# A change to a kernel

A Trainium2 kernel in raw Bass. Each change is traced through the code before it is run; then its result is given, and at the end why.

## The inputs

From the reference program:

~~~python
D_MODEL = 1024
BATCH = 1
SEQ = 256
DEPTH = 2
MEM_LEN = 256
RNN_WIDTH = D_MODEL
RNN_BLOCKS = 4
RNN_BLOCK = RNN_WIDTH // RNN_BLOCKS
CONV_WIDTH = 4
LRU_C = 8.0
HEAD_DIM = 64
N_Q_HEADS = D_MODEL // HEAD_DIM
N_KV_HEADS = 2
GROUP = N_Q_HEADS // N_KV_HEADS
ATTN_WIDTH = N_Q_HEADS * HEAD_DIM
KV_WIDTH = N_KV_HEADS * HEAD_DIM
WINDOW = 128
BLOCK = 128
ROPE_THETA = 500000.0
ROT_DIM = HEAD_DIM // 4
IN_COLS = 2 * RNN_WIDTH + ATTN_WIDTH + 2 * KV_WIDTH + 2 * D_MODEL
CROSS_HEADS = 4
CROSS_HEAD_DIM = D_MODEL // CROSS_HEADS
CROSS_WIDTH = CROSS_HEADS * CROSS_HEAD_DIM
D_FF = -(-8 * D_MODEL // (3 * 256)) * 256
LN_EPS = 1e-5
DEEPNORM_ALPHA = (2 * DEPTH) ** 0.25
DEEPNORM_BETA = (8 * DEPTH) ** -0.25
NEG_INF = -1e30
DEPTH_2 = 1
GRID_W = 64
CTX_LEN = 256
MIX_W = D_MODEL
NA_HEADS = 8
NA_HEAD_DIM = 64
NA_W = NA_HEADS * NA_HEAD_DIM
NA_KH = 8
NA_KW = 16
SGU_GROUPS = 8
SGU_W = MIX_W - NA_W
SGU_GROUP_DIM = SGU_W // SGU_GROUPS
SGU_CHUNK = 128
N_GROUPS = 4
def setup_inputs(seed=0):
    out = dict(first_inputs(seed))
    for name, value in second_inputs(seed + 1).items():
        if name != "x":
            out[name + "_2"] = value
    return out
def setup_inputs(seed=0):
    import zlib
    import numpy as np
    out = dict(_drawn_inputs(seed))
    spreads = {}
    factors = {'conv_b': 6.834,
     'b_rg': 42.13,
     'b_ig': 28.933,
     'sinks': 8.0,
     'q_gain_2': 8.0,
     'k_gain_2': 8.0,
     'rpb_2': 8.0,
     'sgu_ln_2': 200.0,
     'sgu_b_2': 200.0,
     'out_gain_2': 70.4,
     'rg_b_2': 200.0,
     're_b_2': 200.0,
     'rg_w_2': 5.676,
     're_w_2': 6.408,
     'w1_2': 4.788,
     'w3_2': 4.336,
     'w2_2': 4.396}
    for name, (base, spread) in spreads.items():
        noise = np.random.default_rng([zlib.crc32(name.encode()), seed]).standard_normal(out[name].shape)
        drawn = base * np.exp(spread * noise) if base else spread * noise
        out[name] = __import__('jax').numpy.asarray(drawn.astype(out[name].dtype))
    for name, factor in factors.items():
        out[name] = (out[name] * factor).astype(out[name].dtype)
    return out
~~~

## The kernel

This version passes the check below. Parts that the changes do not touch are left out, as marked.

~~~python
from contextlib import ExitStack
import numpy as np
import concourse.bass as bass
from concourse import mybir
F = mybir.dt.float32
R = mybir.dt.float32r
ALU = mybir.AluOpType
ACT = mybir.ActivationFunctionType
AX = mybir.AxisListType
S = 256
D = 1024
DEPTH = 2
# ... lines 13 to 23 left out
def stream_plan():
    plan = []
    def wide(name, l, col, rows=1024):
        for r in range(0, rows, 512):
            plan.append((name, l, r, 512, ((col, 512),)))
    def mlp(a, a2, b, l, n, split):
        def up(c):
            e, j = (l, c) if split is None else (c // split, c % split)
            for r in (0, 512):
                plan.append((a, e, r, 512, ((j * 256, 256), (a2, j * 256, 256))))
        def down(c):
            e, j = (l, c) if split is None else (c // split, c % split)
            plan.append((b, e, j * 256, 256, ((0, 1024),)))
        for c in range(n):
            up(c)
            if split is None and c:
                down(c - 1)
            if split and c % 2:
                down(c - 1)
                down(c)
        if split is None:
            down(n - 1)
# ... lines 46 to 48 left out
    for l in range(DEPTH):
        for c in range(6):
            wide("w_in", l, c * 512)
        plan.append(("w_in", l, 0, 1024, ((3072, 256),)))
        plan.append(("w_rg", l, 0, 1024, ((0, 256),)))
        plan.append(("w_ig", l, 0, 1024, ((0, 256),)))
# ... lines 55 to 76 left out
    for c in range(2):
        wide("w_out_2", 0, c * 512)
# ... lines 79 to 82 left out
class Queue:
    def __init__(self, sem):
        self.sem, self.n, self.items, self.seen = sem, 0, [], {}
    def wait(self, tokens):
        for t in tokens:
# ... lines 88 to 93 left out
            if self.seen.get(id(sem), 0) < value:
                self.seen[id(sem)] = value
                self.items.append(lambda e, sem=sem, value=value: e.wait_ge(sem, value))
    def put(self, fn, waits, inc=True):
        self.wait(waits)
        if inc:
            self.n += 1
            sem = self.sem
            self.items.append(lambda e: fn(e).then_inc(sem, 1))
            return (sem, self.n)
        self.items.append(fn)
# ... lines 105 to 107 left out
def build(nc, ins, outs):
    ctx = ExitStack()
    with ctx:
# ... lines 111 to 117 left out
        h = sb("h", [128, 2, D])
        P0 = [sb(f"P0{k}", [128, 8, S], R) for k in "hl"]
        P1 = [sb(f"P1{k}", [128, 8, S], R) for k in "hl"]
        memT = sb("memT", [128, 8, S])
        arena = sb("arena", [128, 6144])
        lnb = sb("lnb", [128, 2, D])
# ... lines 124 to 141 left out
        PE, AC, VE, GP = (Queue(sem(n)) for n in ("s_pe", "s_act", "s_dve", "s_pool"))
# ... lines 143 to 145 left out
        def arr(off, *shape):
            n = 1
            for x in shape:
                n *= x
            v = tail[:, off - 6144:off - 6144 + n] if off >= 6144 else arena[:, off:off + n]
            if len(shape) == 2:
                v = v.rearrange("p (a b) -> p a b", a=shape[0])
            if len(shape) == 3:
                v = v.rearrange("p (a b c) -> p a b c", a=shape[0], b=shape[1])
            return v
# ... lines 156 to 160 left out
        def act(out, in_, func, *w, bias=0.0, scale=1.0, acc=None):
            if acc is None:
                return AC.put(lambda e: e.activation(out, in_, func, bias=bias, scale=scale), w)
            return AC.put(lambda e: e.activation(out, in_, func, bias=bias, scale=scale, accum_out=acc), w)
# ... lines 165 to 185 left out
        def load(dst, src, *w, s=None):
            q = sem(s)
            SP.wait(w)
            SP.items.append(lambda e: e.dma_start(dst, src).then_inc(q, 16))
# ... lines 190 to 200 left out
        def split(pair, src, *w, free=None, mul=None):
            hi, lo = pair
            a = act(hi, src, ACT.Copy, list(w), free, scale=1.0 if mul is None else mul)
# ... lines 204 to 211 left out
        for n, u in enumerate(plan):
            if u[0] not in WHOLE:
                split_no[n] = len(order)
                order.append(n)
# ... lines 216 to 224 left out
        def emit_dma():
            while state["dma"] < NU:
# ... lines 227 to 231 left out
                SP.items.append(lambda e, n=n: e.dma_start(raw[:, n % RAW, :], ins["ws"][n])
                                .then_inc(s_raw[n % RAW], 16))
        def split_half():
# ... lines 235 to 238 left out
            if n not in slot_of:
                j = used.index(min(used, key=lambda x: -1 if x is None else x))
                free = state["start"] if used[j] is None else spl_free[used[j]]
                if used[j] is not None and free is None:
                    return False
                used[j] = i
                slot_of[n] = (j, free)
            j, free = slot_of[n]
            f = state["half"]
            c = slice(f * 1024, (f + 1) * 1024)
            tok = split([x[:, c] for x in slots[j]], raw[:, n % RAW, c], here(n), free=free)
# ... lines 250 to 261 left out
        def feed(k):
            for _ in range(k):
                split_half()
# ... lines 265 to 281 left out
        side = []
        def tick():
            state["n"] += 1
            if state["n"] % state["pace"] == 0 and side and next(side[0], "end") == "end":
                side.pop(0)
            if state["slow"]:
                feed(1)
        def finish_side():
            while side:
                if next(side[0], "end") == "end":
                    side.pop(0)
# ... lines 293 to 297 left out
        SP.items.append(lambda e: e.dma_start(raw[:, 0, :], ins["ws"][0]).then_inc(s_raw[0], 16))
# ... lines 299 to 313 left out
        def to_fm(src, t, ks, dst, *w, free=None, scale=None, shift=None, mul=None, tb=(7, 6), tmp=None):
            tok = []
            for g in range(0, len(ks), 4):
                i = (g // 4) % 2
                b = tb[(g // 4) % len(tb)]
                bank = banks[b]
                for j in range(4):
                    k = ks[g + j]
                    p = tr(bank[:, j * 128:(j + 1) * 128], src[:, k * 128:(k + 1) * 128],
                           c_ident, list(w), bankfree[b], inc=(j == 3))
                ps = bank[:, :].rearrange("p (a b) -> p a b", a=4)
                k = ks[g]
                ix = (slice(None), slice(k, k + 4), slice(t * 128, (t + 1) * 128))
                if not isinstance(dst, list):
                    v = copy_by(g // 4, dst[ix], ps, p, free)
                    bankfree[b] = [v]
                elif scale is None:
                    v = split(part(dst, *ix), ps, p, free=free, mul=mul)
                    bankfree[b] = [v]
                else:
                    q = tmp[:, i * 512:(i + 1) * 512].rearrange("p (a b) -> p a b", a=4)
                    for j in range(4):
                        s_, b_ = scale[:, k + j:k + j + 1], (0.0 if shift is None else shift[:, k + j:k + j + 1])
                        if g:
                            m = ts(q[:, j, :], ps[:, j, :], s_, b_, ALU.mult, ALU.add, p, free, fm_tmp[i])
                        else:
                            m = act(q[:, j, :], ps[:, j, :], ACT.Identity, p, free, fm_tmp[i], scale=s_, bias=b_)
                    bankfree[b] = [m]
                    v = split(part(dst, *ix), q, m, free=free)
                    fm_tmp[i] = v
                tok.append([v])
            return tok, p
        def gemm_tm(name, srcs, bank_of, evac, cols=512, by_src=False):
            per = 2048 // cols
            units = [take(name, per) for _ in range(8 // per)]
            last = len(units) - 1
            for ui, i in ([(u, i) for i in range(len(srcs)) for u in range(last + 1)] if by_src else
                          [(u, i) for u in range(last + 1) for i in range(len(srcs))]):
                n, w, tok = units[ui]
                x, t, ready = srcs[i]
                b = bank_of(i)
                for kk in range(per):
                    k = ui * per + kk
                    m = mm3(banks[b][:, 0:cols], part(x, slice(None), k, slice(t * 128, (t + 1) * 128)),
                            part(w, slice(None), kk), k == 0, k == 7, tok,
                            ready[0] if k < 4 and len(ready) == 2 else ready,
                            bankfree[b] if k == 0 else None, inc=(kk == per - 1))
                if ui == last:
                    bankfree[b] = evac(i, banks[b], m)
                if i == len(srcs) - 1:
                    release(n, m)
                tick()
# ... lines 366 to 385 left out
        L = {"lnb": None, "P1": None, "h": [[c_h[0]], [c_h[1]]]}
        def load_ln(l, which):
            return [load(lnb[:, i, :], rows_of(ins[f"ln{which}_{k}"], D, l * D), L["lnb"], s=f"d_{k}{l}{which}")
                    for i, k in enumerate("gb")]
        def ln_half(rs, t, n, bank, m):
            x = h[:, t, n * 512:(n + 1) * 512]
            r = stt(x, x, ALPHA, bank[:, :], ALU.mult, ALU.add, m, L["h"][t])
# ... lines 393 to 404 left out
        def normalise(l, which, rs, gb, out, free, fm=True):
# ... lines 406 to 408 left out
            for t in range(2 if fm else 0):
                tok, turned[t] = to_fm(h[:, t, :], t, range(8), P0, rs[t], free=free, scale=vec[:, vo:vo + 8],
                                       shift=vec[:, vo + 8:vo + 16], tmp=arr(A_Q, 1024))
                out["t"].append(tok)
                yield
            for t in range(2):
# ... lines 415 to 417 left out
                L["h"][t] = [v]
                L["lnb"] = v
                yield
        cs = smv(640, 16)
        c_cs = act(cs, cs, ACT.Silu, c_cond)
        cols = smv(560, 64)
        A = {"row": None, "turn": []}
# ... lines 425 to 443 left out
        def ada_cols(c, b=4, b2=5):
            a = ada_row(b)
            pump()
            def turn():
# ... lines 448 to 454 left out
                v = tt(cols[:, o:o + 4], ps[:, :, 0], bb, ALU.add, m, c_vec)
                if c < 4:
                    v = tt(cols[:, 16 + o:20 + o], ps[:, :, 1], bb, ALU.add, m)
                bankfree[b2] = [v]
                A[c] = v
            A["turn"].append(turn)
        A_XC, A_RA, A_I, A_T, A_G = 0, 2048, 4096, 6144, 8192
        A_GATE = 10240
        A_Q = 14336
        V_CW, V_CB, V_RG, V_IG, V_LAM = 0, 32, 40, 48, 56
        def softplus_setup():
# ... lines 466 to 471 left out
            a = act(y, y, ACT.Exp, a, scale=-1.0)
# ... lines 473 to 485 left out
        def mem_setup():
            M = {}
            toks = []
            for t in range(2):
                tok, p = to_fm(ctm[:, t, :], t, range(8), memT, c_mem, tb=(5, 4))
                toks.append(tok)
                yield
            L["memT"], L["lnb"] = toks, p
        def mixer(l, ready, phase):
            vo = l * NVEC
            xc, ra, gi, tn, gg = (arr(o, 8, 256) for o in (A_XC, A_RA, A_I, A_T, A_G))
            sg = arr(A_GATE, 2, 2, D)
            qkv = arr(A_Q, 2, 1280)
            C = {}
            conv = [None] * 8
            def xr_evac(c):
                def evac(j, ps, m):
# ... lines 503 to 506 left out
                    for f in (f0, f0 + 1):
                        a = act(xc[:, f, :], ps[:, f - f0, :], ACT.Identity, m, phase, c_vec, scale=w(3, f),
                                bias=vec[:, vo + V_CB + f:vo + V_CB + f + 1])
                    for f in (f0, f0 + 1):
# ... lines 511 to 515 left out
                        out.append(v)
# ... lines 517 to 524 left out
            for c in range(2):
                gemm_fm("w_in", P0, ready, (2 * c, 2 * c + 1), xr_evac(c))
            for c in range(2):
                gemm_fm("w_in", P0, ready, (2 * c, 2 * c + 1), gr_evac(c))
# ... lines 529 to 533 left out
            src = [(P0, t, ready) for t in range(2)]
            for c in range(2):
                gemm_tm("w_in", src, lambda i, c=c: 2 * c + i, qkv_evac(c * 512, 512))
            if l == 0:
                side.append(mem_setup())
            gemm_tm("w_in", src, lambda i: i, qkv_evac(1024, 256), cols=256)
            finish_side()
            def rotate():
                k3 = qkv[:, :, 0:1152].rearrange("p t (n d) -> p t n d", d=64)
                for t in range(2):
                    x1, x2 = k3[:, t, :, 0:8], k3[:, t, :, 8:16]
                    c, s_ = (bcast_mid(rope[:, t, i, :], 18) for i in range(2))
                    tmp = [arr(A_GATE + 3072 + 144 * i, 18, 8) for i in range(4)]
                    a = tt(tmp[0], x1, c, ALU.mult, C["q"], c_rope, phase, C.get("rot"))
                    b = tt(tmp[1], x2, s_, ALU.mult, C.get("rot"))
                    a2 = tt(tmp[2], x2, c, ALU.mult, C.get("rot"))
                    b2 = tt(tmp[3], x1, s_, ALU.mult, C.get("rot"))
                    a = tt(x1, tmp[0], tmp[1], ALU.subtract, a, b, b2)
                    C["rot"] = tt(x2, tmp[2], tmp[3], ALU.add, a2, b2)
# ... lines 553 to 571 left out
            def recurrence():
                for f in range(8):
                    a1 = act(tn[:, f, :], ra[:, f, :], ACT.Tanh, C["r"], phase, c_sp,
                             scale=sp8[:, 0, 8 * l + f:8 * l + f + 1])
                    a2 = act(ra[:, f, :], ra[:, f, :], ACT.Exp, a1, scale=sp8[:, 1, 8 * l + f:8 * l + f + 1])
                    if f % 2:
# ... lines 578 to 581 left out
                        yield
                for f in range(0, 8, 4):
                    s_ = slice(f, f + 4)
                    a = act(tn[:, s_, :], tn[:, s_, :], ACT.Sqrt, v)
                    v2 = tt(gi[:, s_, :], gi[:, s_, :], tn[:, s_, :], ALU.mult, a, g1)
                    yield
                    for k in range(f, f + 4):
                        v3 = VE.put(lambda e, k=k: e.tensor_tensor_scan(xc[:, k, :], ra[:, k, :], gi[:, k, :], 0.0,
                                                                        ALU.mult, ALU.add), [v2])
                        if k % 2:
                            yield
                    v = tt(xc[:, s_, :], xc[:, s_, :], gg[:, s_, :], ALU.mult, v3, C["gg"])
                    C["yT"] = split(part(P1, slice(None), s_), xc[:, s_, :], v, free=L["P1"])
                    yield
            side.append(recurrence())
            def gate_evac(which, c):
                def evac(t, bank, m):
                    C["sg"] = act(sg[:, which, t, c * 512:(c + 1) * 512], bank[:, :], ACT.Tanh, m, phase, C["rot"],
                                  scale=0.5)
                    return [C["sg"]]
                return evac
            for c in range(4):
                gemm_tm("w_in", src, lambda i, c=c: 2 * (c % 2) + i, gate_evac(c // 2, c % 2))
# ... lines 605 to 607 left out
            qT, kT = arr(0, 8, 256), arr(2048, 2, 256)
            Sb = [arr(2560 + 512 * i, 512) for i in range(3)]
            PTb = [arr(4096 + 512 * i, 4, 128) for i in range(2)]
            kd = arr(5120, 2, 256)
            mx, nm, den, rd = (smv(256 + 32 * i, 32) for i in range(4))
            es = smv(384, 32)
            def attention():
# ... lines 615 to 620 left out
                for t in range(2):
                    for g in range(2):
# ... lines 623 to 629 left out
                        tok.append(a)
# ... lines 631 to 636 left out
                    tok.append(a)
                    yield
# ... lines 639 to 675 left out
                def weigh(i):
                    t, h0, nh = groups[i]
                    J = t + 1
                    for j in range(nh):
                        hd = h0 + 2 * j
                        for jt in range(J):
                            m = mm(banks[6][:, (hd % 8) * 64:(hd % 8 + 1) * 64], PTb[i % 2][:, j * J + jt, :],
                                   qkv[:, jt, 1152 + 64 * (hd // 8):1216 + 64 * (hd // 8)], jt == 0, jt == J - 1,
                                   pt_tok[i], bankfree[6], inc=(j == nh - 1 and jt == J - 1))
                    ptfree[i % 2] = m
                    if h0 % 8 == (1, 5)[t]:
                        g = h0 // 8
                        o = 16 * t + 8 * g
                        v = tt(es[:, o:o + 8], sink[:, l, 8 * g:8 * g + 8], mx[:, o:o + 8], ALU.subtract)
                        a = act(es[:, o:o + 8], es[:, o:o + 8], ACT.Exp, v)
                        v = tt(rd[:, o:o + 8], den[:, o:o + 8], es[:, o:o + 8], ALU.add, a)
                        v = recip(rd[:, o:o + 8], rd[:, o:o + 8], v)
                        v = tt(qkv[:, t, 512 * g:512 * g + 512].rearrange("p (a b) -> p a b", a=8),
                               banks[6][:, :].rearrange("p (a b) -> p a b", a=8), bcast(rd[:, o:o + 8], 64),
                               ALU.mult, v, m)
# ... lines 696 to 704 stand in the diff
                        scores(i)
                    yield
                C["yfm"] = [to_fm(qkv[:, t, 0:1024], t, range(8), P1, C[("y", t, 0)], C[("y", t, 1)], free=L["P1"])[0]
                            for t in range(2)]
            side.append(attention())
            mg = sg[:, 0, :, :]
            mfm = [[], []]
            def br_evac(which, c):
                def evac(t, bank, m):
                    o = sg[:, which, t, c * 512:(c + 1) * 512]
                    v = stt(o, o, 1.0, bank[:, :], ALU.add, ALU.mult, m, C["sg"])
                    if which:
# ... lines 717 to 721 left out
            src = [(P1, t, [C["yT"]]) for t in range(2)]
            mem = []
            for c in range(2):
                gemm_tm("w_br_rnn", src, lambda i, c=c: 2 * c + i, br_evac(0, c))
                if c == 0:
                    mem = [split(part(P0, slice(None), slice(4 * i, 4 * i + 4)), memT[:, 4 * i:4 * i + 4, :],
                                 L["memT"], free=hfree) for i in range(2)]
            L["P1"] = PE.last()
            ckT, v_tm = arr(6144, 8, 256), arr(8192, 2, D)
# ... lines 731 to 741 left out
            for c in range(2):
                gemm_fm("ckv_w", P0, mem, (2 * c, 2 * c + 1), k_evac(c))
            src = [(P0, t, [[m] for m in mem]) for t in range(2)]
            for c in range(2):
                gemm_tm("ckv_w", src, lambda i, c=c: 2 * c + i, v_evac(c))
# ... lines 747 to 749 left out
            src = [(P1, t, C["yfm"][t]) for t in range(2)]
            gemm_tm("w_br_attn", src, lambda i: i, br_evac(1, 0))
            def turn_merged(c):
                for t in range(2):
                    mfm[t] += to_fm(mg[:, t, :], t, range(4 * c, 4 * c + 4), P0, C[("mg", t, c)], free=mfree, mul=0.5,
                                    tb=(7 - t,))[0]
                    yield
            side.append(turn_merged(0))
            gemm_tm("w_br_attn", src, lambda i: 2 + i, br_evac(1, 1))
# ... lines 759 to 761 left out
            side.append(turn_merged(1))
            L["P1"] = PE.last()
            src = [(P0, t, mfm[t]) for t in range(2)]
            gemm_tm("w_out", src, lambda i: i, res_evac(rs, 0))
            gemm_tm("w_out", src, lambda i: 2 + i, res_evac(rs, 1), by_src=True)
            return C, gb, rs
        def cross(l, C, gb, rs):
            kT, v_tm = arr(6144, 8, 256), arr(8192, 2, D)
            qT, Pb = arr(0, 8, 256), arr(2048, 8, 256)
            PTb = [arr(4096 + 512 * i, 4, 128) for i in range(2)]
            X, N = {}, {}
            mend = C["attn_end"]
            side.append(normalise(l, 1, rs, gb, N, PE.last()))
# ... lines 775 to 783 left out
            for c in range(2):
                gemm_fm("cq_w", P0, N["t"], (2 * c, 2 * c + 1), q_evac(c))
            den, mx, nm = smv(256, 8), smv(264, 8), smv(272, 8)
            def attend():
                pt = {}
                ptfree = [None, None]
                def scores(t, hp):
# ... lines 791 to 801 left out
                    for j in range(2):
                        a = act(Pb[:, o + j, :], ps[:, j, :], ACT.Exp, v, mend, scale=0.0625,
# ... lines 804 to 819 left out
                def weigh(hd):
                    b = 2 + hd % 2
                    for dt in range(2):
                        for k in range(2):
                            m = mm(banks[b][:, dt * 256:(dt + 1) * 256],
                                   v_tm[:, k, hd * 256 + dt * 128:hd * 256 + (dt + 1) * 128],
                                   PTb[hd % 2][:, 2 * k:2 * k + 2, :].rearrange("p a b -> p (a b)"), k == 0, k == 1,
                                   pt[hd], C["v"], bankfree[b], inc=(dt == 1 and k == 1))
                    ptfree[hd % 2] = m
                    ps = banks[b][:, :].rearrange("p (a b) -> p a b", a=2)
                    a = split(part(P1, slice(None), slice(2 * hd, 2 * hd + 2)), ps, m, free=L["P1"])
                    bankfree[b] = [a]
                    X[("o", hd)] = a
                for hp in range(2):
                    for t in range(2):
                        scores(t, hp)
                        if t:
                            yield
                turn(0)
                turn(1)
                yield
                for hd in range(2, 6):
                    weigh(hd - 2)
                    if hd < 4:
                        turn(hd)
                    if hd % 2:
                        yield
            at = attend()
            next(at)
            side.append(at)
# ... lines 850 to 854 left out
            src = [(P1, t, oT) for t in range(2)]
            gemm_tm("co_w", src, lambda i: i, res_evac(rs, 0))
            gemm_tm("co_w", src, lambda i: 2 + i, res_evac(rs, 1), by_src=True)
            L["P1"] = PE.last()
            side.append(normalise(l, 2, rs, gb, N, PE.last()))
# ... lines 860 to 863 left out
        def mlp(nch, up, down, ready, gate, paired=False):
            hb = arr(0, 4, 256)
            sb_ = arr(1024, 4, 256)
            start = now()
            done = {}
            def turn_hidden(c):
                p = c % 2
                for t in range(2):
                    for k in range(2):
                        m = tr(banks[7][:, (2 * k + t) * 128:(2 * k + t + 1) * 128],
                               hb[:, (2 * c + t) % 4, k * 128:(k + 1) * 128], done[("hid", c, t)], bankfree[7],
                               inc=(t == 1 and k == 1))
                done[("tr", c)] = m
                a = split(part(P1, slice(None), slice(2 * p, 2 * p + 2)),
                          banks[7][:, :].rearrange("p (a b) -> p a b", a=2), m, free=[start, done.get(("B", c - 2))])
                bankfree[7] = [a]
                done[("hT", c)] = a
            def up_chunk(c):
                units = [take(up, 4) for _ in range(2)]
                for ui, t in ((0, 0), (0, 1), (1, 0), (1, 1)):
                    b = 4 + (2 * c + t) % 3
                    n, w, tok = units[ui]
                    for kk in range(4):
                        k = ui * 4 + kk
                        m = mm3(banks[b][:, :], part(P0, slice(None), k, slice(t * 128, (t + 1) * 128)),
                                part(w, slice(None), kk), k == 0, k == 7, tok,
                                ready[t][0] if k < 4 else ready[t], bankfree[b] if k == 0 else None, inc=(kk == 3))
                    if ui == 0:
                        if t == 1 and c and ("tr", c - 1) not in done:
                            turn_hidden(c - 1)
# ... lines 894 to 909 left out
            def down_chunk(c):
                if ("tr", c - 1) not in done:
                    turn_hidden(c - 1)
                p = (c - 1) % 2
                n, w, tok = take(down, 2)
                for t in range(2):
                    for hf in range(2):
                        b = 2 * hf + t
                        for k in range(2):
                            m = mm3(banks[b][:, :], part(P1, slice(None), 2 * p + k, slice(t * 128, (t + 1) * 128)),
# ... lines 920 to 935 left out
            L["P1"] = PE.last()
            return done
        sq = arr(4096, D)
        ctxr = memT[:, :, :].rearrange("p a b -> p (a b)").rearrange("p (t d) -> p t d", t=2)
        cn = []
        ss, rs_ = smv(200, 8), smv(208, 8)
        Q = {"sq": None}
        def rms_rows(i, src, n, dst, *w):
            a = act(sq[:, 0:n], src, ACT.Square, list(w), Q["ph"], Q["sq"], acc=ss[:, i:i + 1])
            Q["sq"] = a
            v = ts(ss[:, i:i + 1], ss[:, i:i + 1], 1.0 / n, EPS, ALU.mult, ALU.add, a)
            g = gtt(rs_[:, i:i + 1], ss[:, i:i + 1], mhalf[:, 0:1], ALU.pow, v)
            return ts(dst, src, rs_[:, i:i + 1], None, ALU.mult, None, g, list(w), Q["ph"])
        hT = [to_fm(h[:, t, :], t, range(8), P0, c_h[t])[0] for t in range(2)]
# ... lines 950 to 952 left out
        for l in range(DEPTH):
            C, gb, rs = mixer(l, hT, now())
            if l == DEPTH - 1:
                c_ctx = load(ctxr, ins["ctx"].rearrange("a (t p) d -> p (a t) d", p=128), C["attn_end"], s="d_ctx")
            tok = cross(l, C, gb, rs)
            if l == DEPTH - 1:
                Q["ph"] = now()
                def ctx_rows():
                    for t in range(2):
                        cn.append(rms_rows(2 + t, ctxr[:, t, :], D, ctxr[:, t, :], c_ctx))
                        yield
                side.append(ctx_rows())
# ... lines 965 to 971 left out
            side.append(normalise(l, 3, rs, gb, N, PE.last(), fm=l < DEPTH - 1))
# ... lines 973 to 978 left out
        ph = now()
        bias = arr(A_GATE, 2, 8, 256)
        c_bias = load(bias, ins["bias"], ph, s="d_bias")
        gab = lnb
        c_gab = [load(gab[:, i, :], rows_of(ins["b_ada"], D, o), L["lnb"], s=f"d_gab{i}")
                 for i, o in enumerate((2048, 5120))]
        rb = smv(400, 20)
        c_rb = [load(smv(400, 4), rows_of(ins["rg_b"], 4), ph, s="d_rb0"),
                load(smv(404, 16), rows_of(ins["re_b"], 16), ph, s="d_rb1")]
        xs = arr(2048, 2, D)
        Q["ph"] = ph
        v1 = ts(cols[:, 8:16], cols[:, 8:16], 1.0, None, ALU.add, None, [A[c] for c in range(4)])
# ... lines 991 to 998 stand in the diff
        ona = memT[:, 0:4, :].rearrange("p a b -> p (a b)").rearrange("p (t d) -> p t d", t=2)
        ub, vb = arr(A_Q, 2, 512), arr(A_Q + 1024, 2, 512)
        Z = {}
        def rms_heads(i, bank, m, dst, gain, kcol):
            ps = bank[:, :].rearrange("p (a b) -> p a b", a=8)
            a = act(sqb, bank[:, :], ACT.Square, m, ph, Z.get("sq"))
            s8, r8 = smv(216 + 8 * (i % 2), 8), smv(232 + 8 * (i % 2), 8)
            v = red(s8, sqb.rearrange("p (a b) -> p a b", a=8), ALU.add, a)
            Z["sq"] = v
            v = ts(s8, s8, 1.0 / 64, EPS, ALU.mult, ALU.add, v)
            g = gtt(r8, s8, mhalf[:, 0:8], ALU.pow, v)
            nb = nrm[i]
            v = tt(nb.rearrange("p (a b) -> p a b", a=8), ps, bcast(r8, 64), ALU.mult, g, Z.get(("n", i)), ph)
            def turn():
                yield
# ... lines 1014 to 1016 left out
                Z[("n", i)] = t_
                e_ = ts(dst[:, :, kcol:kcol + 128], banks[b][:, :].rearrange("p (a b) -> p a b", a=4), gain, None,
                        ALU.mult, None, t_, ph)
                bankfree[b] = [e_]
                Z["qk"] = e_
                yield
            side.append(turn())
            return [v]
        def ada_wide(i, o):
            a = ada_row(0)
            m = mm(banks[1][:, :], sel[:, :], row[:, :], True, True, a, c_sel, bankfree[1], inc=True)
            A["row"] = m
            g_ = gab[:, i, o * 512:(o + 1) * 512]
            v = tt(g_, g_, banks[1][:, :], ALU.add, m, c_gab)
# ... lines 1031 to 1040 stand in the diff
        def v2_evac(i, bank, m):
            Z["v"] = copy_by(i, vt[:, (i + 2) % 4, :], bank[:, :], m, ph, Z.get("v"))
            return [Z["v"]]
        gemm_tm("w_in_2", both, lambda i: i, lambda i, bank, m: rms_heads(i, bank, m, kT, kg, kcol[i]))
        gemm_tm("w_in_2", both, lambda i: (4, 5, 0, 1)[i], v2_evac)
        gemm_tm("w_in_2", xsrc, lambda i: 2 + i, lambda i, bank, m: rms_heads(i, bank, m, qT, qg, i * 128))
        def gelu_evac(dst, key):
            def evac(i, bank, m):
                Z[key if key == "u" else (key, i)] = act(dst[:, i, :], bank[:, :], ACT.Gelu_apprx_tanh, m, ph)
                return [AC.last()]
            return evac
        gemm_tm("w_in_2", xsrc, lambda i: i, gelu_evac(ub, "u"))
        finish_side()
        ph2 = now()
        Sb = [arr(512 * i, 512) for i in range(3)]
        PTb = [arr(1536 + 512 * i, 4, 128) for i in range(2)]
        mx2, nm2, dn2 = smv(256, 16), smv(272, 16), smv(288, 16)
        y2 = arr(2560, 2, D)
        sq = arr(A_Q + 2048, 512)
        ws = memT[:, 4:8, :].rearrange("p a b -> p (a b)").rearrange("p (a b) -> p a b", a=8)
        c_ws = load(ws, ins["sgu_w"], ph2, s="d_ws")
        lnw = arr(4608, 512)
        c_lnw = load(lnw, rows_of(ins["sgu_ln"], 512), ph2, s="d_lnw")
        Q["ph"] = ph2
        def attention2():
# ... lines 1066 to 1068 left out
            def scores(i):
# ... lines 1070 to 1072 left out
                m = mm(banks[b][:, :], qT[p:p + 64, hd // 2, t * 128:(t + 1) * 128], kT[p:p + 64, hd // 2, :], True, True,
                       Z["qk"], bankfree[b], inc=True)
# ... lines 1075 to 1087 left out
                a = act(PTb[i % 2], banks[7][:, :].rearrange("p (a b) -> p a b", a=4), ACT.Copy, m, ptfree[i % 2], ph2)
                bankfree[7] = [a]
                pt[i] = a
            def weigh(i):
                t, hd = items[i]
                for j in range(4):
                    m = mm(banks[6][:, hd * 64:(hd + 1) * 64], PTb[i % 2][:, j, :], vt[:, j, hd * 64:(hd + 1) * 64],
                           j == 0, j == 3, pt[i], Z["v"], bankfree[6], inc=(j == 3))
                ptfree[i % 2] = m
                if hd == 7:
                    v = recip(dn2[:, 8 * t:8 * t + 8], dn2[:, 8 * t:8 * t + 8], ex[i])
                    v = tt(ona[:, t, :].rearrange("p (a b) -> p a b", a=8), banks[6][:, :].rearrange("p (a b) -> p a b", a=8),
                           bcast(dn2[:, 8 * t:8 * t + 8], 64), ALU.mult, v, m, ph2)
# ... lines 1101 to 1109 stand in the diff
                    scores(i)
                yield
        def gating(t):
            o = 304 + 16 * t
            a = VE.put(lambda e: e.bn_stats(smv(o, 6), vb[:, t, :]), [Z[("vs", t)]])
            a = VE.put(lambda e: e.bn_aggr(smv(o + 6, 2), smv(o, 6)), [a])
            b_ = ts(smv(o + 8, 1), smv(o + 7, 1), EPS, None, ALU.add, None, a)
            g = gtt(smv(o + 9, 1), smv(o + 8, 1), mhalf[:, 0:1], ALU.pow, b_)
            v = ts(vb[:, t, :], vb[:, t, :], smv(o + 6, 1), smv(o + 9, 1), ALU.subtract, ALU.mult, g)
            v = tt(vb[:, t, :], vb[:, t, :], lnw, ALU.mult, v, c_lnw)
            yield
            b = 2 + t
            for hd in range(8):
# ... lines 1123 to 1127 left out
            bankfree[b] = [v]
            v = tt(x, x, ub[:, t, :], ALU.mult, v, Z["u"])
            yield
            Z[("sg", t)] = rms_rows(5 + 2 * t, x, 512, y2[:, t, 512:1024], v)
        side.append(attention2())
        gemm_tm("w_in_2", xsrc, lambda i: 2 + i, gelu_evac(vb, "vs"))
        xfree = PE.last()
        for t in range(2):
            g_ = gating(t)
            next(g_)
            side.append(g_)
        finish_side()
        yt = [to_fm(y2[:, t, :], t, range(8), P0, Z[("na", 0)], Z[("na", 1)], Z[("sg", t)], scale=ogain, free=xfree,
# ... lines 1141 to 1146 stand in the diff
                s_ = slice(c * 512, (c + 1) * 512)
# ... lines 1148 to 1167 stand in the diff
                m = mm3(banks[4][:, 20 * t:20 * t + 20], part(P0, slice(None), k, slice(t * 128, (t + 1) * 128)),
                        [rwh[:, k, :], rwl[:, k, :]], k == 0, k == 7, fT[t], c_rws, bankfree[4], inc=(k == 7))
        rows = [p[:, :, :].rearrange("p a b -> p (a b)").rearrange("p (t d) -> p t d", t=2) for p in P1]
        rfree = now()
        for i in range(8):
            p, t, g = i // 4, (i // 2) % 2, i % 2
            b = (6, 7, 5)[i % 3]
            for j in range(4):
                k = 4 * g + j
                m_ = tr(banks[b][:, j * 128:(j + 1) * 128], f32(P0[p][:, k, t * 128:(t + 1) * 128]), fT[t], bankfree[b],
                        inc=(j == 3))
            a_ = act(rows[p][:, t, 512 * g:512 * g + 512], banks[b][:, :], ACT.Copy, m_, rfree)
            bankfree[b] = [a_]
# ... lines 1181 to 1186 left out
        v = tt(lg, banks[4][:, 0:40].rearrange("p (a b) -> p a b", a=2), bcast_mid(rb, 2), ALU.add, m, c_rb, Q["ph"])
# ... lines 1188 to 1237 left out
        def finish(done):
            fo = [arr(4096 + 512 * i, 512) for i in range(4)]
            for t in range(2):
                for n in range(2):
                    s_ = slice(n * 512, (n + 1) * 512)
                    o = fo[2 * n + t]
                    v = tt(o, banks[2 * n + t][:, :], gab[:, 1, s_], ALU.mult, done[("acc", t, n)], Z[("g", 1)])
                    v = tt(h[:, t, s_], h[:, t, s_], o, ALU.add, v)
                SP.wait([v])
                SP.items.append(lambda e, t=t: e.dma_start(outs[0][0, t * 128:(t + 1) * 128, :], h[:, t, :])
                                .then_inc(s_out, 16))
            SP.items.append(lambda e: e.wait_ge(s_out, 32))
# ... lines 1250 to 1257 left out
        def sparse():
            hb, sb_ = arr(0, 2, 256), arr(1024, 2, 256)
# ... lines 1260 to 1266 left out
            def gather(e):
                for g in range(2):
# ... lines 1269 to 1276 left out
                    T["x", e, g] = split(part(P0, slice(None), slice(4 * g, 4 * g + 4), slice(0, 128)), ps, m,
                                         free=[p0_free, g_("up", e - 1)])
                    bankfree[b] = [T["x", e, g]]
            def back(b):
                return P0[0][:, 4 + 2 * b:6 + 2 * b, 128:256]
# ... lines 1282 to 1294 left out
            def up(e, c):
                b = 4 + c
                for ui, (n, w, tok) in enumerate([take("w1_2", 4) for _ in range(2)]):
                    for kk in range(4):
                        k = 4 * ui + kk
                        m = mm3(banks[b][:, :], part(P0, slice(None), k, slice(0, 128)), part(w, slice(None), kk),
                                k == 0, k == 7, tok, T["x", e, ui], bankfree[b] if k == 0 else None, inc=(kk == 3))
                    if ui == 0:
                        release(n, m)
                        feed(1)
                        if c:
                            turn_hidden(e, 0)
                        feed(1)
# ... lines 1308 to 1314 left out
                feed(1)
            def turn_hidden(e, c):
                for k in range(2):
                    m = tr(banks[7][:, k * 128:(k + 1) * 128], hb[:, c, k * 128:(k + 1) * 128], T["hid", e, c],
                           bankfree[7], inc=(k == 1))
                T["tr", e, c] = m
                v = split(part(P0, slice(None), slice(2 * c, 2 * c + 2), slice(128, 256)),
                          banks[7][:, 0:256].rearrange("p (a b) -> p a b", a=2), m, free=[p0_free, g_("dn", e - 1, c)])
                bankfree[7] = [v]
                T["hT", e, c] = v
            def down(e, c):
                n, w, tok = take("w2_2", 2)
                for hf in range(2):
                    b = 4 + hf
                    cols_ = slice(hf * 512, (hf + 1) * 512)
                    for k in range(2):
                        m = mm3(banks[b][:, :], part(P0, slice(None), 2 * c + k, slice(128, 256)),
                                part(w, slice(None), k, cols_), c == 0 and k == 0, c == 1 and k == 1, tok,
                                T["hT", e, c], bankfree[b] if c == 0 and k == 0 else None, inc=(k == 1))
                    if c:
                        v = split(part(Y, slice(None), cols_), banks[b][:, :], m, free=[start, g_("sc", e - 1)])
                        bankfree[b] = [v]
                        T["y", e, hf] = v
                T["dn", e, c] = m
                release(n, m)
# ... lines 1340 to 1342 left out
                        b = 2 * hf + t
                        for p in range(2):
                            m = mm(banks[b][:, :], back(e % 2)[:, t, :], Y[p][:, hf * 512:(hf + 1) * 512],
                                   e == 0 and p == 0, e == NEXP - 1 and p == 1, T["y", e, hf], T["B", e],
                                   bankfree[b] if e == 0 else None, inc=(p == 1))
                        done[("acc", t, hf)] = m
                T["sc", e] = m
            onehot(0)
            gather(0)
            turn_onehot(0)
            onehot(1)
            state["slow"] = True
            feed(2)
# ... lines 1356 to 1366 stand in the diff
                if e + 1 < NEXP:
# ... lines 1368 to 1376 stand in the diff
            mlp_ready = fT
            finish(mlp(2 * NEXP, "w1_2", "w2_2", mlp_ready, lambda c, t: gate[:, 16 * t + c // 2:16 * t + c // 2 + 1],
                       paired=True))
        engines = (SP, AC, VE, PE)
        for q in engines:
            q.wait([v_flag])
        saved = [(q.n, dict(q.seen), q.items) for q in engines]
        kept = (dict(state), list(raw_free), list(spl_free), dict(split_tok), [list(b) for b in bankfree],
                list(used), dict(slot_of))
        ways = []
        for way in (sparse, dense):
            for q, (n, seen, _) in zip(engines, saved):
                q.n, q.seen, q.items = n, dict(seen), []
# ... lines 1390 to 1399 left out
            ways.append([q.items for q in engines])
# ... lines 1401 to 1427 left out
def _layout(x):
# ... lines 1429 to 1435 left out
    for i, (name, l, r, rows, runs) in enumerate(plan):
        a = one[name](l) if name in one else w[name][l]
        parts = []
        for run in runs:
            src, (c, n) = (a, run) if len(run) == 2 else (two[run[0]](l), run[1:])
            parts.append(src[r:r + rows, c:c + n].reshape(rows // 128, 128, n).transpose(1, 0, 2))
        ws[i] = np.concatenate(parts, axis=2).reshape(128, 2048)
    cols = []
    def col(a):
        a = a.reshape(-1, 128)
        cols.extend(a)
# ... lines 1447 to 1469 left out
    rw = np.concatenate([w["rg_w_2"][0], w["re_w_2"][0].transpose(1, 0, 2).reshape(D, 16)], axis=1)
    return {
        "ws": ws, "vecs": np.stack(cols, axis=1), "ident": np.eye(128, dtype=f32), "pos": np.tile(np.array([4, 3, 2, 1], f32), (128, 2)),
# ... lines 1473 to 1481 left out
def kernel(**inputs):
# ... lines 1483 to 1491 left out
    out = nc.dram_tensor("out_0_dram", (1, S, D), _mybir.dt.float32, kind="ExternalOutput").ap()
# ... lines 1493 to 1495 left out
~~~

## The check

Each version is built for the chip and then run in the instruction-level simulator with its race detector on. The run must end, and the outputs must be finite and agree with the reference within bounds. A version can fail by a data race, a semaphore race, a deadlock, NaN or inf, wrong values, a read of memory that it has not written, or a refusal by the build. The simulator fills memory that was never written with NaN and refuses most reads of bytes that still belong to an earlier tile.

## Change 1, to the kernel above

~~~diff
--- before.py
+++ after.py
@@ -696,9 +696,9 @@
                         bankfree[6] = [v]
                         C[("y", t, g)] = v
                 n = len(groups)
-                for i in range(n + 3):
-                    if i >= 3:
-                        weigh(i - 3)
+                for i in range(n + 4):
+                    if i >= 4:
+                        weigh(i - 4)
                     if 2 <= i < n + 2:
                         turn(i - 2)
                     if i < n:
@@ -991,8 +991,9 @@
         v2 = ts(cols[:, 24:32], cols[:, 24:32], 1.0, None, ALU.add, None, v1)
         v3 = ts(cols[:, 40:48], cols[:, 40:48], 1.0, None, ALU.add, None, [A[c] for c in range(6, 10)])
         xn = [rms_rows(t, h[:, t, :], D, xs[:, t, :], L["h"][t]) for t in range(2)]
-        cT = [to_fm(ctxr[:, t, :], t, range(8), P1, cn[t], scale=cols[:, 24:32], shift=cols[:, 16:24],
-                    free=[L["P1"], v2, v1], tb=(7, 6), tmp=arr(A_Q, 1024))[0] for t in range(2)]
+        def ctx_fm(t):
+            return to_fm(ctxr[:, t, :], t, range(8), P1, cn[t], scale=cols[:, 24:32], shift=cols[:, 16:24],
+                    free=[L["P1"], v2, v1], tb=(7, 6), tmp=arr(A_Q, 1024))[0]
         kT, vt, qT = arr(6144, 4, 512), arr(8192, 4, 512), arr(5120, 4, 256)
         sqb = arr(4096, 512)
         nrm = [arr(512 * i, 512) for i in range(4)]
@@ -1031,10 +1032,16 @@
             bankfree[1] = [v]
             Z[("g", i)] = v
             pump()
+        cT, xT = [], [[], []]
         for o in range(2):
+            cT.append(ctx_fm(o))
             ada_wide(0, o)
-        xT = [to_fm(xs[:, t, :], t, range(8), P0, xn[t], scale=cols[:, 8:16], shift=cols[:, 0:8], free=[v1] + ph,
-                    tb=(5, 4), tmp=arr(A_Q, 1024))[0] for t in range(2)]
+        def x_fm():
+            for t in range(2):
+                xT[t] += to_fm(xs[:, t, :], t, range(8), P0, xn[t], scale=cols[:, 8:16], shift=cols[:, 0:8],
+                               free=[v1] + ph, tb=(5, 4), tmp=arr(A_Q, 1024))[0]
+                yield
+        side.append(x_fm())
         xsrc = [(P0, t, xT[t]) for t in range(2)]
         both = [(P1, t, cT[t]) for t in range(2)] + xsrc
         kcol = (256, 384, 0, 128)
@@ -1101,9 +1108,9 @@
                     bankfree[6] = [v]
                     Z[("na", t)] = rms_rows(4 + 2 * t, ona[:, t, :], 512, y2[:, t, 0:512], v)
             n = len(items)
-            for i in range(n + 3):
-                if i >= 3:
-                    weigh(i - 3)
+            for i in range(n + 4):
+                if i >= 4:
+                    weigh(i - 4)
                 if 2 <= i < n + 2:
                     turn(i - 2)
                 if i < n:
@@ -1141,6 +1148,9 @@
                     tmp=arr(A_GATE, 1024))[0] for t in range(2)]
         ysrc = [(P0, t, yt[t]) for t in range(2)]
         Q["ph"] = now()
+        xs = arr(2560, 2, D)
+        sq = arr(5120, D)
+        xn_ = {}
         mo = [arr(512 * i, 512) for i in range(4)]
         def merge_evac(c):
             def evac(t, bank, m):
@@ -1148,20 +1158,19 @@
                 o = mo[2 * c + t]
                 v = tt(o, bank[:, :], gab[:, 0, s_], ALU.mult, m, Z[("g", 0)], Q["ph"])
                 Z[("x", t, c)] = tt(h[:, t, s_], h[:, t, s_], o, ALU.add, v)
+                if c:
+                    xn_[t] = rms_rows(t, h[:, t, :], D, xs[:, t, :], Z[("x", t, 0)], Z[("x", t, 1)])
                 return [v]
             return evac
         for c in range(2):
             if c == 0:
                 cst = arr(2048, 384)
                 c_cst = load(cst, ins["cst"], Q["ph"], s="d_cst")
-            gemm_tm("w_out_2", ysrc, lambda i, c=c: 2 * c + i, merge_evac(c))
+            gemm_tm("w_out_2", ysrc, lambda i, c=c: 2 * c + i, merge_evac(c), by_src=c == 1)
         yfree = PE.last()
         fT = []
-        xs = arr(2560, 2, D)
-        sq = arr(5120, D)
         for t in range(2):
-            xn_ = rms_rows(t, h[:, t, :], D, xs[:, t, :], Z[("x", t, 0)], Z[("x", t, 1)])
-            fT.append(to_fm(xs[:, t, :], t, range(8), P0, xn_, scale=cols[:, 40:48], shift=cols[:, 32:40],
+            fT.append(to_fm(xs[:, t, :], t, range(8), P0, xn_[t], scale=cols[:, 40:48], shift=cols[:, 32:40],
                             free=[yfree, v3], tmp=arr(A_GATE, 1024))[0])
         for t in range(2):
             for k in range(8):
@@ -1356,11 +1365,14 @@
             for e in range(NEXP):
                 up(e, 0)
                 up(e, 1)
+                feed(1)
+                down(e, 0)
+                turn_hidden(e, 1)
+                feed(1)
                 if e + 1 < NEXP:
                     gather(e + 1)
                 feed(1)
-                down(e, 0)
-                turn_hidden(e, 1)
+                down(e, 1)
                 feed(1)
                 if e:
                     scatter(e - 1)
@@ -1368,9 +1380,7 @@
                     turn_onehot(e + 1)
                     if e + 2 < NEXP:
                         onehot(e + 2)
-                feed(1)
-                down(e, 1)
-                feed(3)
+                feed(2)
             scatter(NEXP - 1)
             finish(done)
         def dense():
~~~

### Trace

1. Hunks in order.
 - Mixer `attention`: `weigh` lags `scores` by 4 trips, not 3. Touches `PTb` (2 slots), `ptfree`, bank 6.
 - `cT` becomes a function `ctx_fm(t)`. Touches P1, banks 7/6, `arr(A_Q, 1024)`.
 - `ctx_fm(o)` is called before each `ada_wide(0, o)`; `xT` is filled by a side generator `x_fm`. Touches P0, banks 5/4, `tmp`, the lists `xT[t]`.
 - `attention2`: the same lag of 4.
 - Merge: `xs`, `sq` are bound earlier, `rms_rows` moves into `merge_evac`, and the second `w_out_2` gemm uses `by_src`.
 - `fT` reads `xn_[t]`.
 - `sparse`: `gather(e + 1)` moves behind `down(e, 0)`, and `down(e, 1)` moves in front of `scatter(e - 1)`. Touches P0, Y, banks 0 to 5 and 7, and gather's bank.

2. Lag of 4 in the mixer. Can `turn(k)` overwrite a `PTb` slot that `weigh` has yet to read? `turn(k)` runs in trip i = k+2. That trip starts with `weigh(i - 4)` = `weigh(k - 2)`, which sets `ptfree[k % 2] = m`. Slot k % 2 last belonged to k-2, so the token exists before `turn(k)` asks for it. First trips: i = 2 turn(0), i = 3 turn(1), i = 4 weigh(0) then turn(2) in slot 0. Last trip: i = n+3 gives weigh(n-1). `turn` and `scores` keep their distance of 2, so the three `Sb` slots are unaffected. Closed by `ptfree[i % 2] = m`.

3. Lag of 4 in `attention2`. The printed copy into `PTb[i % 2]` waits on `ptfree[i % 2]`, and `weigh` sets it the same way. Bank 6 is still evacuated at `hd == 7` in order. Closed likewise.

4. `ctx_fm`. `both` is built after the loop that appends both entries of `cT`, so `cT[0]` and `cT[1]` exist. `ada_wide` uses bank 1, and its `ada_row(0)` is given bank 0; `to_fm` uses 7 and 6. The `tmp` halves are guarded by `fm_tmp[i]`. Between the old and the new place only views and functions are defined, plus `ada_wide`, which writes `gab` (lnb). No conflict.

5. `x_fm`. `xsrc` holds the list objects, and `xT[t] += ...` extends them in place, so late filling is visible. Are they filled before the matmuls that read P0? The first `w_in_2` gemm has per = 4 and two units, in the order (0,0) tick, (0,1) tick, (0,2), tick, (0,3). Source 2 reads `xT[0]` and source 3 reads `xT[1]`. If a tick steps side each time and `x_fm` is first in `side`, tick 1 fills `xT[0]` and tick 2 fills `xT[1]`, in time. With `state["pace"]` at 2 and the wrong phase, `xT[1]` would be empty at (0,3) and no wait would be emitted. The lines that set `pace` and empty `side` before this point are left out. The step stays open as a possibility, not a finding.

6. Regions for the deferred `x_fm`. `xs` is 2048..4095, `nrm` 0..2047, `sqb` 4096..4607, `qT` 5120..6143, `kT` 6144..8191, `vt` 8192..10239, `tmp` 14336..15359. `ub` shares `tmp`, but its write waits on a matmul issued after the earlier gemms that wait on both `xT` lists. The regions are disjoint or ordered.

7. Merge. `xs` at 2560..4607 coincides with `y2`. The write in `rms_rows` waits on `Q["ph"] = now()`, taken after the `to_fm` of `y2` was issued. `mo` ends at 2047, `cst` at 2431, and `sq` is 5120..6143. In the c = 1 gemm with `by_src`, source 0 finishes both units, then evacuates; `Z[("x", 0, 0)]` exists from the c = 0 gemm, and `Z[("x", 0, 1)]` is set one line earlier. `xn_[0]` and `xn_[1]` are both set before `fT`. Closed.

8. `sparse`, feeds and takes. Per expert before: 1, 1, 1, then 3 feeds. After: 1, 1, 1, then 1 + 2. Before `down(e, 0)` there is one and before `down(e, 1)` three in both versions. The order of `take` stays up, up, down, down. Closed.

9. `gather(e + 1)` now lies between `down(e, 0)` and `down(e, 1)`, while banks 4 and 5 hold an open sum. Does gather use bank 4 or 5? Its bank line is left out. Its P0 columns are 0:128, freed by `g_("up", e - 1)` in its own numbering, and `down` reads columns 128:256. Memory is clear; the bank remains unknown.

10. `Y`. `down(e, 1)` ends with `v = split(part(Y, slice(None), cols_), banks[b][:, :], m, free=[start, g_("sc", e - 1)])`. `scatter(e)` reads `Y[p][:, hf * 512:(hf + 1) * 512]` and ends with `T["sc", e] = m`. Neither index into Y contains the expert, so there is one Y pair. Who now sets `T["sc", e - 1]` before `down(e, 1)` looks it up?
 Old order at e = 1: scatter(0) sets `T["sc", 0]`, then down(1, 1) waits on it.
 New order at e = 0: down(0, 1) writes Y, no scatter. At e = 1: down(1, 1) is issued, looks up `("sc", 0)`, and only afterwards `scatter(0)` is issued. The key does not exist yet. The lookup must tolerate absent keys, since e = 0 asks for `("sc", -1)`, so it yields no wait.

11. Is the pair ordered in some other way? PE issues the down(1, 1) matmuls for hf = 0 and hf = 1, then the scatter(0) matmuls. The split for hf = 0 waits on its own `m`, then writes Y from the activation queue (`split` starts with `act(hi, src, ...)`). scatter(0) waits on `T["y", 0, hf]` and `T["B", 0]`, and at e == 0 on `bankfree[b]`. None of these printed operands is the token `T["y", 1, hf]`. So PE reads Y for expert 0 while the split of expert 1 writes the same bytes, with nothing between them. The Trainium skill's architecture page says that engines run in parallel and synchronize only through semaphores, and calls unsynced access to the same memory a real hazard.
 Middle trip e = 5: down(5, 1) asks for `("sc", 4)`, set only later that trip. Again no wait. The last trip issues down(NEXP-1, 1), then scatter(NEXP-2); scatter(NEXP-1) follows the loop.

12. Consequences. If the split wins, scatter(e - 1) uses expert e's rows with expert e-1's one-hot, so the values would be wrong too. The race detector meets the unordered pair at e = 1, before any output comparison. No wait is circular: the missing one only removes an edge, so no deadlock arises. The `back` buffers remain safe, since `turn_onehot(e + 1)` is still issued after `scatter(e - 1)`.

13. Weighing. Step 10 is certain whenever the sparse way runs, which the flag decides at run time; the fault does not exist in `dense`. Steps 5 and 9 are only possible and rest on unseen lines. The forecast is a data race on Y between the split of `down(e, 1)` and the matmuls of `scatter(e - 1)`, first at e = 1.

Verdict before the run: it fails with a data race (chance of passing: 5 in 100).

### Result

The version failed with a data race.

~~~text
RaceCondition: Single-core race (core 0)
WRITE(Yh) without proper synchronization with prior op READ(Yh) which is PE instruction #6628, but this WRITE is only synchronized with PE instructions through #6619.
Prior Instruction I-14948 :  PE Matmult out=[dt.float32@bank1_set:[[512, 128], [1, 512]]] in=[dt.float32r@Yh_set:[[1024, 128], [1, 512]], dt.float32r@P0h_set+1408:[[2048, 128], [1, 128]]] start_tensor_calc=True stop_tensor_calc=False tile_size=(128, 128) tile_position=(0, 0) 
Current Instruction I-2639 : ACT Activation wait:S[s_pe]>=762 out=[dt.float32r@Yh_set:[[1024, 128], [1, 512]]] in=[dt.float32@bank4_set:[[512, 128], [1, 512]], 0, 1, 0] func=ActivationFunctionType.Copy  update:S[s_act]++1
~~~

## Trying a fix

Steps 10 and 11 found this fault. The current instruction is the `hf` = 0 `split` of down(1, 1), from bank4 into `Yh`; PE #6628 is scatter(0) into bank1, reading `back(0)` at P0h+1408. The split's wait reaches only #6619. `scatter(e - 1)` must be issued before `down(e, 1)`, so that `g_("sc", e - 1)` finds its token.

~~~diff
--- before.py
+++ after.py
@@ -1373,8 +1373,8 @@
                     gather(e + 1)
                 feed(1)
+                if e:
+                    scatter(e - 1)
                 down(e, 1)
                 feed(1)
-                if e:
-                    scatter(e - 1)
                 if e + 1 < NEXP:
                     turn_onehot(e + 1)
~~~

With `scatter(e - 1)` issued first, `T["sc", e - 1]` exists when `down(e, 1)` asks for it, so both halves of Y wait for the earlier reads. Scatter uses banks 0 to 3, clear of the open sums in banks 4 and 5. Feed counts and the order of takes stay. The remaining risk is gather's left-out bank during those sums, and values that the race kept from being compared. A pass is likely. Chance of passing: 86 in 100.

The patched version passed the check.

The run confirms that issuing `scatter(e - 1)` first cures the race on Y; it was not run on a chip. `gather(e + 1)` still stands between the two `down` calls, and `down(e, 1)` still precedes `turn_onehot(e + 1)` and `onehot(e + 2)`. Only its place in front of `scatter(e - 1)` is given up. The pass bears on all hunks together and proves none alone.

## Why change 1 failed

One Y pair serves all experts, so the split of one expert may overwrite it only after the scatter of the expert before has read it. `free=[start, g_("sc", e - 1)]` protects it only if `T["sc", e - 1]` is already set when `down(e, 1)` is issued. Before the change `scatter(e - 1)` was issued first and set it. The definition of `g_` is left out; that a missing key yields no wait follows from its use with `("sc", -1)` at e = 0, and the message, whose wait reaches only #6619, agrees. A chip could be harmed too: the Trainium skill's architecture page says engines run in parallel and synchronize only through semaphores.

The trace in hindsight. The forecast was right, and step 10 decided it. Steps 5 and 9 rested on left-out lines (`pace`, gather's bank). The patched version keeps `x_fm` and keeps `gather(e + 1)` between `down(e, 0)` and `down(e, 1)`, and it passed with its values compared. That settles both steps for the simulated run: neither doubt became a fault there.

To carry over. When a producer and a delayed consumer of one shared buffer are reordered in an issuing loop, check that the token guarding the overwrite is already set when the writer looks it up, since a lookup that tolerates missing keys silently drops the wait.
